# A change to a kernel

A Trainium2 kernel in raw Bass. Each change is traced through the code before it is run; then its result is given, and at the end why.

## The inputs

From the reference program:

~~~python
D_MODEL = 1024
BATCH = 1
SEQ = 512
DEPTH = 1
A_HEADS = 8
A_HEAD_DIM = 128
A_WIDTH = A_HEADS * A_HEAD_DIM
IDX_HEADS = 8
IDX_DIM = 64
TOPK_MAX = 256
Q_BLOCK = 64
B_HEADS = 8
B_KEY_DIM = 128
B_VAL_DIM = 128
B_QK_WIDTH = B_HEADS * B_KEY_DIM
B_V_WIDTH = B_HEADS * B_VAL_DIM
CONV_WIDTH = 4
CHUNK = 64
ROPE_THETA = 500000.0
ROPE_FRACTION = 4
EPS = 1e-6
SPLIT_SIZES = (A_WIDTH, A_WIDTH, A_WIDTH, A_WIDTH,
               IDX_HEADS * IDX_DIM, IDX_DIM, IDX_HEADS,
               B_QK_WIDTH, B_QK_WIDTH, B_V_WIDTH, B_V_WIDTH, B_HEADS, B_HEADS,
               D_MODEL, D_MODEL)
D_IN = 4 * A_WIDTH + IDX_HEADS * IDX_DIM + IDX_DIM + IDX_HEADS + 2 * B_QK_WIDTH + 2 * B_V_WIDTH + 2 * B_HEADS + 2 * D_MODEL
kernel_name = "hybrid_dsa_gdn_gated_merge_block"
_drawn_inputs = setup_inputs
def setup_inputs(seed: int = 0) -> dict:
    key = jax.random.key(seed)
    ks = jax.random.split(key, 20)
    nrm = jax.random.normal
    d = D_MODEL
    conv_ch = 2 * B_QK_WIDTH + B_V_WIDTH
    dt = jnp.exp(jax.random.uniform(ks[10], (DEPTH, B_HEADS), minval=np.log(1e-3), maxval=np.log(1e-1)))
    return {
        "x": nrm(ks[0], (BATCH, SEQ, d), jnp.float32),
        "c": nrm(ks[1], (BATCH, d), jnp.float32),
        "positions": (jnp.arange(SEQ, dtype=jnp.int32)[None, :]
                      + jax.random.randint(ks[2], (BATCH, 1), 0, 1024, dtype=jnp.int32)),
        "w_ada": nrm(ks[3], (DEPTH, d, 3 * d), jnp.float32) * (0.5 * d ** -0.5),
        "b_ada": nrm(ks[4], (DEPTH, 3 * d), jnp.float32) * 0.01,
        "pre_norm_gain": 1.0 + 0.05 * nrm(ks[5], (DEPTH, d), jnp.float32),
        "post_norm_gain": 1.0 + 0.05 * nrm(ks[6], (DEPTH, d), jnp.float32),
        "w_in": nrm(ks[7], (DEPTH, d, D_IN), jnp.float32) * d ** -0.5,
        "idx_k_ln_gain": 1.0 + 0.05 * nrm(ks[8], (DEPTH, IDX_DIM), jnp.float32),
        "idx_k_ln_bias": 0.02 * nrm(ks[9], (DEPTH, IDX_DIM), jnp.float32),
        "dn_conv_w": nrm(ks[11], (DEPTH, CONV_WIDTH, conv_ch), jnp.float32) * CONV_WIDTH ** -0.5,
        "dn_a_log": jnp.log(jax.random.uniform(ks[12], (DEPTH, B_HEADS), minval=1.0, maxval=16.0)),
        "dn_dt_bias": dt + jnp.log(-jnp.expm1(-dt)),
        "dn_norm_gain": 1.0 + 0.05 * nrm(ks[13], (DEPTH, B_VAL_DIM), jnp.float32),
        "w_a_out": nrm(ks[14], (DEPTH, A_WIDTH, d), jnp.float32) * A_WIDTH ** -0.5,
        "w_b_out": nrm(ks[15], (DEPTH, B_V_WIDTH, d), jnp.float32) * B_V_WIDTH ** -0.5,
        "w_o": nrm(ks[16], (DEPTH, d, d), jnp.float32) * d ** -0.5,
    }
def setup_inputs(seed=0):
    import zlib
    import numpy as np
    out = dict(_drawn_inputs(seed))
    spreads = {}
    factors = {'b_ada': 3.62, 'idx_k_ln_gain': 4.176, 'idx_k_ln_bias': 6.978, 'dn_norm_gain': 2.752}
    for name, (base, spread) in spreads.items():
        noise = np.random.default_rng([zlib.crc32(name.encode()), seed]).standard_normal(out[name].shape)
        drawn = base * np.exp(spread * noise) if base else spread * noise
        out[name] = __import__('jax').numpy.asarray(drawn.astype(out[name].dtype))
    for name, factor in factors.items():
        out[name] = (out[name] * factor).astype(out[name].dtype)
    return out
~~~

## The kernel

This version passes the check below. Parts that the changes do not touch are left out, as marked.

~~~python
from contextlib import ExitStack
import numpy as np
import concourse.bass as bass
from concourse import mybir
ALU = mybir.AluOpType
ACT = mybir.ActivationFunctionType
AX_X = mybir.AxisListType.X
F32 = mybir.dt.float32
F32R = mybir.dt.float32r
BF16 = mybir.dt.bfloat16
I32 = mybir.dt.int32
P = 128
D = 1024
S = 512
KT = D // P
NT = S // P
HEADS = 8
HD = 128
IDX_HEADS, IDX_DIM = 8, 64
TOPK = min(256, S // 4)
CONV = 4
# ... lines 22 to 40 left out
SUB = 16
R_CONV, R_GAIN, R_BADA, R_C = 0, CONV * 24, CONV * 24 + 8, CONV * 24 + 24
R2_LNG, R2_LNB, R2_NG = 0, 1, 2
RING = 4
# ... lines 45 to 73 left out
def constants():
# ... lines 75 to 86 left out
    cols = np.zeros((P, 4 + SUB * SUB), np.float32)
    for n, (rot, group) in enumerate(((HD // 4, P), (IDX_DIM // 4, IDX_DIM))):
        half = rot // 2
# ... lines 90 to 95 left out
class Steps:
    def __init__(self, sem, steps):
        self.sem, self.steps, self.made = sem, list(steps), 0
        assert len(set(self.steps)) == len(self.steps)
    def at(self, step, h=0):
        return self.sem, h * len(self.steps) + (self.steps.index(step) + 1)
    def inc(self, step):
        assert self.steps[self.made % len(self.steps)] == step, (step, self.steps[self.made % len(self.steps)])
        self.made += 1
        return self.sem, 1
# ... lines 106 to 110 left out
def program(nc, ctx, x, c, positions, w_ada, b_ada, pre_gain, post_gain, w_in, ln_gain, ln_bias, conv_w, a_log,
            dt_bias, norm_gain, w_a_out, w_b_out, w_o, cst_in, cols_in, out):
    cursor = [-(-nc.sbuf_base // 64) * 64]
    def place(name, shape, dt=F32, at=None):
        size = int(np.prod(shape[1:])) * (2 if dt == BF16 else 4)
        size = -(-size // 64) * 64
        if at is None:
            at = cursor[0]
            cursor[0] += size
        assert at + size <= nc.sbuf_usable_end, (name, at + size, nc.sbuf_usable_end)
        where[name] = at
        return nc.alloc_sbuf_tensor_at(name, list(shape), dt, offset=at)
# ... lines 123 to 125 left out
    cols = place("cols", [P, 4 + SUB * SUB])
    pcol = place("pcol", [P, 2, P])
    small_cols = place("small_cols", [P, 64])
# ... lines 129 to 132 left out
    eps_k = place("eps_k", [P, 4])
# ... lines 134 to 137 left out
    h_hi = place("h_hi", [P, KT, S], F32R)
    h_lo = place("h_lo", [P, KT, S], F32R)
# ... lines 140 to 142 left out
    base = cursor[0]
# ... lines 144 to 183 left out
    zero = place("zero", [P, 4 * NT * (P // SUB) * (SUB * P + SUB) // P], at=where["kd"])
# ... lines 185 to 201 left out
    th_b = place("th_b", [P, S], at=where["score"])
    ysum = [place("ysum0", [P, S], at=where["tab_sin"]), place("ysum1", [P, S], at=where["tab_cos"])]
    gate = place("gate", [P, D], at=where["binv"])
    ada = [place("ada0", [P, D], at=where["diag"]), place("ada1", [P, D], at=where["tz"] + ROW)]
    x_res = place("x_res", [P, NT, D], at=where["h_hi"])
    out_sb = place("out_sb", [P, NT, D], at=where["h_lo"])
# ... lines 208 to 214 stand in the diff
    pos_i = place("pos_i", [P, S], I32, at=where["w_hi"])
    pos_f = place("pos_f", [P, S], at=where["w_hi"] + S * 4)
    prow = place("prow", [P, P], at=where["w_hi"] + 2 * S * 4)
    prow2 = place("prow2", [3, P], at=where["w_hi"] + 2 * S * 4 + P * 4)
    gc_dram = nc.dram_tensor("gc_rows", (HEADS, S), F32).ap()
    STEP = SUB * P + SUB
# ... lines 221 to 223 left out
    ps = ctx.enter_context(nc.psum_tensor("ps", [P, 8, S], F32))
    def bank(b):
        return ps[:, b, :]
    def tiles(ap):
        return ap.rearrange("p (i f) -> p i f", i=NT)
    ident, triu, ones = cst[:, C_ID, :], cst[:, C_TRIU, :], cst[:, C_ONES, :]
    def over_tiles(block):
        return cst[:, block:block + 1, :].to_broadcast([P, NT, P])
    G, GC, GL, BETA, EGC, EKD, EGL, NBEGC, HBETA, TMP, NBETA = range(11)
    SS, RK, RK2, LCOL, VCOL, KCOL, SSQ, RQ = range(8)
    def gh(slot, h, n=P):
        v = gsc[:, slot, :, h:h + 1]
        return v.to_broadcast([P, NT, n]) if n > 1 else v
# ... lines 237 to 242 left out
    def per_tile(ap, n=P):
        return ap.unsqueeze(2).to_broadcast([P, NT, n])
    def pcol_at(n, h):
        return pcol[:, 0, n + h:n + h + 1]
    def blk(i):
        return slice(i * P, (i + 1) * P)
    def upper(i):
        return slice(i * P + 64, (i + 1) * P)
    def keys(qt):
        return slice(SO[qt], SO[qt] + (qt + 1) * P)
    def sem(name):
# ... lines 254 to 261 stand in the diff
    s_raw = [sem(f"weights_loaded{s}") for s in range(RING)]
    s_gct, s_zero = sem("decay_rows_stored"), sem("inverse_tiles_zeroed")
    s_low = [sem(f"key_decay_loaded{h}") for h in range(HEADS)]
    s_pb = sem("query_decay_loaded")
    s_lst = [sem(f"lower_stored{h}") for h in range(HEADS)]
    s_blk = [sem("lower_blocks_loaded0"), sem("lower_blocks_loaded1")]
    s_inv = [sem("inverse_stored0"), sem("inverse_stored1")]
# ... lines 269 to 284 stand in the diff
                                    "gc", "dkd", "nbeta", "hbeta", "nbegc", "kx", "ksh", "kss", "kcc", "kE", "kO"])
    small_pool = steps("small_pool", ["ms", "rstd"])
    iq_act = steps("iq_act", ["q"])
    iq_dve = steps("iq_dve", ["sh", "ss", "ad"])
    iq_pool = steps("iq_pool", ["cc"])
    LOGITS = [(hd, qt) for hd in range(IDX_HEADS) for qt in (1, 2, 3)]
    logit_pe = steps("logit_pe", [f"l{hd}_{qt}" for hd, qt in LOGITS])
    logit_act = steps("logit_act", [f"r{hd}_{qt}" for hd, qt in LOGITS])
    logit_dve = steps("logit_dve", [f"s{hd}_{qt}" for hd, qt in LOGITS]
# ... lines 294 to 314 left out
    solve_pe = steps("solve_pe", ["kT", "Z16", "dU16", "Z32", "T16", "dU32", "qk", "Z64", "ssq", "T32", "dU64", "vT"])
    solve_act = steps("solve_act", ["kd", "T16", "T32", "ssq", "vb"])
# ... lines 317 to 320 left out
    scan_pool = steps("scan_pool", ["r2", "ms", "ms2", "rs", "f"])
# ... lines 322 to 327 left out
    attend_act = steps("attend_act", ["Vt", "e0", "e1", "e2", "e3", "pc0", "pc1", "pc2", "pc3", "hi"])
    attend_dve = steps("attend_dve", ["m0", "m1", "m2", "m3", "nb", "rc", "p0", "p1", "p2", "p3", "oa", "lo"])
# ... lines 330 to 335 left out
    norm_pool = steps("norm_pool", [f"{a}{t}" for t in range(NT) for a in ("ms", "rs")])
# ... lines 337 to 351 left out
    def _(sp):
        sp.dma_start(prow[R_CONV:R_CONV + 96, :], conv_w.rearrange("w (m p) -> (w m) p", p=P)).then_inc(s_rows, 16)
        sp.dma_start(prow[R_GAIN:R_GAIN + 8, :], pre_gain.rearrange("(m p) -> m p", p=P)).then_inc(s_rows, 16)
        sp.dma_start(prow[R_BADA:R_BADA + 16, :], b_ada[0:2 * D].rearrange("(m p) -> m p", p=P)).then_inc(s_rows, 16)
        sp.dma_start(prow[R_C:R_C + 8, :], c.rearrange("a (m p) -> (a m) p", p=P)).then_inc(s_rows, 16)
        sp.dma_start(cst[:, 0:1, :], cst_in[:, 0:1, :]).then_inc(s_rows, 16)
# ... lines 358 to 371 stand in the diff
            sp.dma_start(x_sb[:, i, :], x[blk(i), :]).then_inc(s_x[i], 16)
        for k in range(4, KT - 1):
            conditioning(k)
        sp.dma_start(cst[:, 1:, :], cst_in[:, 1:, :]).then_inc(s_cst, 16)
        sp.dma_start(small_cols[:, 48:56], a_log.rearrange("(a n) -> a n", a=1).to_broadcast([P, 8])).then_inc(s_sc, 16)
        sp.dma_start(small_cols[:, 56:64], dt_bias.rearrange("(a n) -> a n", a=1).to_broadcast([P, 8])).then_inc(s_sc, 16)
# ... lines 378 to 385 left out
        def load(q):
# ... lines 387 to 393 left out
            if q >= RING:
                sp.wait_ge(lo_made, q - RING + 1)
            sp.dma_start(raw[:, q % RING, :, :], src).then_inc(s_raw[q % RING], 16)
        def clear():
            sp.wait_ge(*pro_pool.at("zero"))
            for n in range(2):
                sp.dma_start(inv_dram[n].rearrange("(p f) -> p f", p=P), zero[:]).then_inc(s_zero, 16)
        def key_decay(h):
            sp.dma_start(L[:, h].rearrange("p i f -> p (i f)"), gc_dram[h:h + 1, :].to_broadcast([P, S])).then_inc(s_low[h], 16)
        def query_decay(h):
            if h >= 1:
                sp.wait_ge(*q_pool.at("qe", h - 1))
            sp.dma_start(P_b[:], gc_dram[h:h + 1, :].to_broadcast([P, S])).then_inc(s_pb, 16)
# ... lines 407 to 436 left out
        def gate_weights(k):
            if k == 0:
                sp.wait_ge(*attend_pe.at("pv", HEADS - 1))
                sp.wait_ge(*attend_dve.at("lo", HEADS - 1))
            if k >= 2:
                sp.wait_ge(*gate_dve.at(f"g{k - 2}"))
            sp.dma_start(ada[k % 2][:], w_ada[k * P:(k + 1) * P, 2 * D:3 * D]).then_inc(s_gada[k % 2], 16)
        def gate_rows():
            sp.wait_ge(*gate_dve.at(f"g{KT - 1}"))
            sp.dma_start(ada[0][:], b_ada[2 * D:3 * D].rearrange("(a n) -> a n", a=1).to_broadcast([P, D])).then_inc(s_bc, 16)
            sp.dma_start(ada[1][:], post_gain.rearrange("(a n) -> a n", a=1).to_broadcast([P, D])).then_inc(s_bc, 16)
# ... lines 448 to 451 left out
        for r in range(-13, N_ROUNDS + 8):
# ... lines 453 to 479 left out
            if r == R_MIX[7] + 6:
                unit_ready(sp, "GB", KT - 1)
                sp.dma_start(x_res[:], x.rearrange("(i p) d -> p i d", p=P)).then_inc(s_xres, 16)
        for t in range(NT):
            sp.wait_ge(*norm_dve.at(f"x{t}"))
            sp.dma_start(out[t * P:(t + 1) * P, :], out_sb[:, t, :]).then_inc(s_out, 16)
        sp.wait_ge(s_out, 16 * NT)
    @block.tensor
    def _(pe):
        def project(q, rhs_hi, rhs_lo, ks, m=P):
            slot, out_ap = q % RING, ps[0:m, q % PROJ_BANKS, :]
# ... lines 491 to 499 left out
        def h_rhs(k):
            return h_hi[:, k, :]
        def hl_rhs(k):
            return h_lo[:, k, :]
        def part(r):
            q, quarter = r // 4 + 2, r % 4
            kind = UNITS[q][0]
            if quarter == 0 and q >= PROJ_BANKS:
                take_wait(pe, q - PROJ_BANKS)
            ks = range(2 * quarter, 2 * quarter + 2)
            if kind == "BO":
                if quarter == 0 and UNITS[q][1] == 0:
                    pe.wait_ge(*scan_dve.at("olo", HEADS - 1))
                project(q, lambda k: ob_hi[:, k, :], lambda k: ob_lo[:, k, :], ks)
            elif kind == "AO":
                if UNITS[q][1] == 0:
                    for k in ks:
                        pe.wait_ge(*attend_dve.at("lo", k))
# ... lines 518 to 523 stand in the diff
            for k in ks:
                pe.wait_ge(s_ada[k], 16)
                for n in range(4):
                    mm = pe.matmul(bank(2 + n), cb[:, k, :], w_ada_sb[:, k, n * S:(n + 1) * S], start=(k == 0),
                                   stop=(k == KT - 1))
            return mm
        pe.wait_ge(*pro_dve.at("cb"))
# ... lines 531 to 556 stand in the diff
                for i in range(NT):
                    mm = pe.transpose(ps[:, 6, i * P:i * P + N_SMALL], smT[0:N_SMALL, blk(i)], ident[0:N_SMALL, 0:N_SMALL])
                mm.then_inc(*small_pe.inc("smT"))
            elif r == 6:
                pe.wait_ge(*small_dve.at("g"))
                g_all = gsc[:, G, :, :].rearrange("p i h -> p (i h)")
                pe.matmul(ps[:, 6, 0:NT * HEADS], triu, g_all, start=True, stop=True).then_inc(*small_pe.inc("gc"))
                pe.matmul(ps[:, 6, NT * HEADS:2 * NT * HEADS], ones, g_all, start=True, stop=True).then_inc(
                    *small_pe.inc("gl"))
                for i in range(NT):
                    mm = pe.matmul(ps[0:HEADS, 7, blk(i)], gsc[:, G, i, :], triu, start=True, stop=True)
                mm.then_inc(*small_pe.inc("gcT"))
                pe.wait_ge(*small_dve.at("kd1"))
                for i in range(NT):
                    mm = pe.transpose(ps[:, 5, blk(i)], kdup[:, i, :], ident)
                mm.then_inc(*small_pe.inc("kT"))
        def logits(r):
            for m, (hd, qt) in enumerate(LOGITS):
# ... lines 575 to 581 left out
                if m >= 2:
                    pe.wait_ge(*logit_act.at("r{}_{}".format(*LOGITS[m - 2])))
                n = (qt + 1) * P
                pe.matmul(ps[:, 6 + m % 2, 0:n], iq[:, hd // 2, blk(qt)], kpad[:, hd % 2, 0:n], start=True,
                          stop=True).then_inc(*logit_pe.inc(f"l{hd}_{qt}"))
        def gram(h):
# ... lines 588 to 594 left out
            for i in range(NT):
                mm = pe.matmul(ps[:, 5, blk(i)], kraw[:, h, blk(i)], kraw[:, h, blk(i)], start=True, stop=True)
            mm.then_inc(*gram_pe.inc("gram"))
        def solve(h, rel):
# ... lines 599 to 641 left out
            elif rel == 9:
# ... lines 643 to 652 left out
                mm.then_inc(*solve_pe.inc("ssq"))
# ... lines 654 to 658 left out
            elif rel == 12:
# ... lines 660 to 665 left out
                pe.wait_ge(*solve_act.at("ssq", h))
# ... lines 667 to 669 left out
        def scan(h, rel):
# ... lines 671 to 679 left out
            elif rel in (18, 21, 24):
                i = (rel - 15) // 3
                pe.wait_ge(*scan_dve.at(f"st{i - 1}", h))
                pe.matmul(ps[:, 7, P:2 * P], kraw[:, h, blk(i)], state[:, (i - 1) % 2, :], start=True, stop=True).then_inc(
# ... lines 684 to 712 left out
        def attend(h, rel):
            qk = qk2[h % 2]
            if rel == 0:
# ... lines 716 to 720 left out
                for i in range(NT):
                    mm = pe.transpose(ps[:, 5, blk(i)], vT[:, blk(i)], ident)
                mm.then_inc(*attend_pe.inc("Vt"))
            elif rel in (1, 2):
# ... lines 725 to 734 left out
                for qt in (0, 1) if rel == 1 else (2, 3):
                    n = (qt + 1) * P
                    pe.matmul(ps[:, SB[qt], 0:n], qk[:, 0, blk(qt)], qk[:, 1, 0:n], start=True, stop=True).then_inc(
                        *attend_pe.inc(f"s{qt}"))
            elif rel in (5, 6):
                for kt in (0, 1) if rel == 5 else (2, 3):
                    for qt in range(kt, NT):
                        if kt == 0:
                            pe.wait_ge(*attend_dve.at(f"p{qt}", h))
                        mm = pe.transpose(ps[:, SB[kt], blk(qt)], prob[:, SO[qt] + kt * P:SO[qt] + (kt + 1) * P], ident)
# ... lines 745 to 750 left out
                                   stop=(kt == NT - 1), skip_group_check=True)
                mm.then_inc(*attend_pe.inc("pv"))
        def gate_sum():
            pe.wait_ge(*gate_dve.at(f"g{KT - 1}"))
            pe.wait_ge(*attend_act.at("pc3", HEADS - 1))
            for n in range(2):
# ... lines 757 to 762 stand in the diff
                solve(h, r - R_DELTA[h])
            for h in range(HEADS):
                attend(h, r - R_ATT[h])
            for h in range(HEADS):
                if r == R_GRAM[h]:
                    gram(h)
            small(r)
# ... lines 770 to 776 stand in the diff
            pair = slice(1, 3) if g % 2 == 0 else slice(0, 4, 3)
            pe.wait_ge(hi_made, Q_OUT + 2 * g + 2)
            pe.wait_ge(lo_made, Q_OUT + 2 * g + 2)
            if g == 0:
                order = ([(t, k) for t in (1, 2, 3) for k in range(KT - 1)] + [(t, KT - 1) for t in (1, 2, 3)]
                         + [(0, k) for k in range(KT)])
# ... lines 783 to 786 left out
            for t, k in order:
# ... lines 788 to 791 left out
                pe.matmul(o_ap, y_hi[k][:, blk(t)], w_hi[:, pair, k, :], start=(k == 0), stop=False)
                pe.matmul(o_ap, y_hi[k][:, blk(t)], w_lo[:, pair, k, :], start=False, stop=False)
                mm = pe.matmul(o_ap, y_lo[k][:, blk(t)], w_hi[:, pair, k, :], start=False, stop=(k == KT - 1))
# ... lines 795 to 797 left out
                mm.then_inc(unit_done, 2)
    @block.scalar
    def _(act):
        def split(q, n=P):
            slot = q % RING
            act.wait_ge(s_raw[slot], (q // RING + 1) * 16 + (16 if slot == 0 else 0))
# ... lines 804 to 809 stand in the diff
        for i in range(NT):
            act.wait_ge(s_x[i], 16)
            if i > 0:
# ... lines 813 to 831 stand in the diff
        def small(r):
            if r == 0:
                unit_ready(act, "S", 0)
                act.activation(smT[0:N_SMALL, :], ps[0:N_SMALL, 0, :], ACT.Copy).then_inc(*small_act.inc("smT"))
            elif r == 1:
                act.wait_ge(*small_dve.at("sm"))
                act.activation(gsc[:, TMP, :, :], sm[:, :, SM_BETA:SM_BETA + HEADS], ACT.Tanh, scale=0.5).then_inc(
                    *small_act.inc("tanh"))
                act.wait_ge(*small_dve.at("az"))
                act.activation(gsc[:, EGC, :, :], gsc[:, EKD, :, :], ACT.Exp, scale=-1.0).then_inc(*small_act.inc("ab"))
                act.wait_ge(s_sc, 32)
                act.activation(small_cols[:, 48:56], small_cols[:, 48:56], ACT.Exp).then_inc(*small_act.inc("na"))
# ... lines 844 to 846 left out
            elif r == 6:
                act.wait_ge(*small_pe.at("gcT"))
                act.activation(gcT[:], ps[0:HEADS, 7, :], ACT.Copy).then_inc(*small_act.inc("gcT"))
# ... lines 850 to 853 left out
        def index_rows(r):
            for n in range(4):
                if r == ends_at("I", n):
                    unit_ready(act, "I", n)
                    act.wait_ge(s_zero, 2 * 16)
                    act.activation(iq[:, n, :], bank(unit_bank("I", n)), ACT.Copy).then_inc(*iq_act.inc("q"))
            for m, (hd, qt) in enumerate(LOGITS):
                if r != ends_at("I", hd // 2) + 4 + m % 6 // 2:
                    continue
                act.wait_ge(*logit_pe.at(f"l{hd}_{qt}"))
                if m >= 2:
                    act.wait_ge(*logit_dve.at("s{}_{}".format(*LOGITS[m - 2])))
                n = (qt + 1) * P
                act.activation(relu[:, m % 2, 0:n], ps[:, 6 + m % 2, 0:n], ACT.Relu, scale=IDX_DIM ** -0.5).then_inc(
                    *logit_act.inc(f"r{hd}_{qt}"))
        def merge_gate(n):
            unit_ready(act, "GA", n)
            act.activation(th[:, n, :], bank(unit_bank("GA", n)), ACT.Tanh, scale=0.5).then_inc(*ga_act.inc("t"))
        def key(h, rel):
            if rel == 0:
                unit_ready(act, "K", h)
                act.activation(kraw[:, h, :], bank(unit_bank("K", h)), ACT.Copy, scale=pcol_at(R_CONV + 3 * 24 + 8, h)).then_inc(
                    *key_act.inc("tap"))
            elif rel == 2:
# ... lines 878 to 882 left out
                act.activation(tz[:, 1, :], kraw[:, h, :], ACT.Tanh, scale=0.5).then_inc(*key_act.inc("tanh"))
# ... lines 884 to 893 left out
        def rows(h, rel):
            if rel == 4:
# ... lines 896 to 901 left out
                act.activation(yq[:], bank(unit_bank("Q", h)), ACT.Copy, scale=pcol_at(R_CONV + 3 * 24, h)).then_inc(
                    *q_act.inc("tap"))
            elif rel == 6:
# ... lines 905 to 907 left out
                act.activation(tz[:, 0, :], yq[:], ACT.Tanh, scale=0.5).then_inc(*q_act.inc("tanh"))
            elif rel == 8:
# ... lines 910 to 912 left out
                act.activation(yv[:], bank(unit_bank("V", h)), ACT.Copy, scale=pcol_at(R_CONV + 3 * 24 + 16, h)).then_inc(
                    *v_act.inc("tap"))
            elif rel == 10:
                act.wait_ge(*v_dve.at("3", h))
                act.wait_ge(*q_dve.at("s", h))
                act.activation(tz[:, 0, :], yv[:], ACT.Tanh, scale=0.5).then_inc(*v_act.inc("tanh"))
            elif rel == 12:
# ... lines 920 to 923 left out
                act.activation(tz[:, 1, :], bank(unit_bank("Z", h)), ACT.Tanh, scale=0.5).then_inc(*z_act.inc("tanh"))
        def solve(h, rel):
# ... lines 926 to 932 left out
            elif rel == 5:
                act.wait_ge(*solve_pe.at("T16", h))
                act.activation(T[:], tiles(bank(4)), ACT.Copy).then_inc(*solve_act.inc("T16"))
            elif rel == 10:
                act.wait_ge(*solve_pe.at("T32", h))
                act.activation(T[:], tiles(bank(4)), ACT.Copy).then_inc(*solve_act.inc("T32"))
                act.wait_ge(*solve_pe.at("ssq", h))
                act.activation(kst[:, SSQ, h, :], ps[:, 5, 0:NT], ACT.Copy).then_inc(*solve_act.inc("ssq"))
# ... lines 941 to 948 left out
        def scan(h, rel):
            if rel in (17, 20, 23, 26):
                i = (rel - 17) // 3
                act.wait_ge(*scan_pe.at(f"O{i}", h))
                act.activation(o_tok[:, i, :], ps[:, 6, P:2 * P], ACT.Copy).then_inc(*scan_act.inc(f"o{i}"))
# ... lines 954 to 965 left out
            elif rel == 30:
                act.wait_ge(*scan_dve.at("og", h))
                act.activation(ob_hi[:, h, :], obt[:], ACT.Copy).then_inc(*scan_act.inc("ohi"))
        def attention_rows(h, r):
            if r == ends_at("AQ", h):
# ... lines 971 to 978 left out
                act.activation(qk2[h % 2][:, 0, :], bank(unit_bank("AQ", h)), ACT.Copy).then_inc(*aq_act.inc("c"))
            if r == ends_at("AK", h):
                unit_ready(act, "AK", h)
                act.activation(qk2[h % 2][:, 1, :], bank(unit_bank("AK", h)), ACT.Copy).then_inc(*ak_act.inc("c"))
            if r == ends_at("AV", h):
# ... lines 984 to 988 left out
                act.activation(vT[:], bank(unit_bank("AV", h)), ACT.Copy).then_inc(*av_act.inc("c"))
            if r == ends_at("AZ", h):
# ... lines 991 to 995 left out
                act.activation(za[:], bank(unit_bank("AZ", h)), ACT.Tanh, scale=0.5).then_inc(*az_act.inc("c"))
        SB = (3, 4, 6, 7)
        def attend(h, rel):
            if rel == 0:
# ... lines 1000 to 1002 left out
                act.activation(Vt[:].rearrange("p i f -> p (i f)"), bank(5), ACT.Copy).then_inc(*attend_act.inc("Vt"))
            elif rel == 3:
                act.wait_ge(*attend_dve.at("nb", h))
                for qt in range(NT):
                    act.activation(prob[:, keys(qt)], prob[:, keys(qt)], ACT.Exp, bias=amx[:, 1, qt:qt + 1],
                                   scale=HD ** -0.5, accum_out=amx[:, 2, qt:qt + 1]).then_inc(*attend_act.inc(f"e{qt}"))
            elif rel in (6, 7):
                for kt in (0, 1) if rel == 6 else (2, 3):
# ... lines 1011 to 1013 left out
                    act.activation(probT[:, PO[kt]:PO[kt] + S - kt * P], ps[:, SB[kt], kt * P:S], ACT.Copy).then_inc(
                        *attend_act.inc(f"pc{kt}"))
            elif rel == 9:
# ... lines 1017 to 1019 left out
                act.activation(oa_hi[h][:], oat[:], ACT.Copy).then_inc(*attend_act.inc("hi"))
        def mix(m, r):
            if r == ends_at("GB", m):
# ... lines 1023 to 1027 left out
                act.activation(th_b[:], bank(unit_bank("GB", m)), ACT.Tanh, scale=0.5).then_inc(*mix_act.inc("tb"))
            if r == ends_at("AO", m):
# ... lines 1030 to 1032 left out
                act.activation(y_hi[m][:], ysum[0][:], ACT.Copy, scale=0.5).then_inc(*mix_act.inc("yhi"))
        def inverse(b, rel):
            if rel == -4:
                if b == 1:
                    act.wait_ge(s_inv[0], 2 * 16)
                act.activation(binv[:, 1], cols[:, 4:].rearrange("p (i j) -> p i j", i=SUB), ACT.Copy).then_inc(
                    *inv_act.inc("T"))
            elif rel == SUB // 2:
                act.wait_ge(*inv_dve.at(f"r{SUB - 1}", b))
                act.activation(binv[:, 2], binv[:, 1].rearrange("p i j -> p j i"), ACT.Copy).then_inc(*inv_act.inc("U"))
        for r in range(N_ROUNDS):
# ... lines 1044 to 1066 left out
            if r % 4 == 1 and RING <= r // 4 + 4 < len(UNITS):
                split(r // 4 + 4)
        mix(KT - 1, N_ROUNDS)
        for q in range(Q_OUT + 2, Q_OUT + 8):
            split(q)
        for t in range(NT):
            act.wait_ge(*norm_pe.at(f"t{t}"))
            act.activation(oscr[:, t, :], ps[:, 2 * t:2 * t + 2, :], ACT.Square,
                           accum_out=small_cols[:, t:t + 1]).then_inc(*norm_act.inc(f"sq{t}"))
    @block.gpsimd
    def _(pool):
        def split(q, n=P):
            slot = q % RING
            pool.wait_ge(hi_made, q + 1)
            if q >= RING:
                pool.wait_ge(unit_done, q - RING + 1)
            pool.tensor_tensor(w_lo[:, slot, :, 0:n], raw[:, slot, :, 0:n], w_hi[:, slot, :, 0:n].bitcast(F32),
                               ALU.subtract).then_inc(lo_made, 1)
        pool.memset(nhalf[:], -0.5).then_inc(*pro_pool.inc("half"))
        pool.memset(eps_k[:], 4.0 * EPS).then_inc(*pro_pool.inc("eps_k"))
        pool.wait_ge(*pro_pool.at("eps_k"))
        for i in range(NT):
            pool.wait_ge(*pro_act.at(f"ssq{i}"))
        pool.tensor_scalar(small_cols[:, 4:8], small_cols[:, 0:4], 1.0 / D, EPS, ALU.mult, ALU.add).then_inc(
            *pro_pool.inc("ms"))
        pool.wait_ge(*pro_pool.at("ms"))
        pool.tensor_tensor(small_cols[:, 4:8], small_cols[:, 4:8], nhalf[:, 0:4], ALU.pow).then_inc(*pro_pool.inc("rstd"))
        pool.wait_ge(*pro_act.at("cos"))
# ... lines 1095 to 1109 stand in the diff
        pool.wait_ge(*pro_pool.at("kpadE"))
        pool.memset(kpad[0:64, 1, :], 0.0).then_inc(*pro_pool.inc("kpadO"))
        pool.wait_ge(*pro_pool.at("kpadO"))
        pool.memset(zero[:], 0.0).then_inc(*pro_pool.inc("zero"))
        def small(r):
            if r == 1:
                pool.wait_ge(*small_dve.at("var"))
                pool.tensor_scalar(small_cols[:, 40:44], small_cols[:, 36:40], 1.0 / IDX_DIM, EPS, ALU.mult, ALU.add).then_inc(
                    *small_pool.inc("ms"))
                pool.wait_ge(*small_pool.at("ms"))
                pool.tensor_tensor(small_cols[:, 40:44], small_cols[:, 40:44], nhalf[:, 0:4], ALU.pow).then_inc(
                    *small_pool.inc("rstd"))
# ... lines 1122 to 1128 left out
        def up_decay(h):
# ... lines 1130 to 1132 left out
            pool.tensor_tensor(Dup[:], tiles(P_b[:]), gh(GC, h, P), ALU.subtract).then_inc(*up_pool.inc("y"))
# ... lines 1134 to 1141 left out
        def query(h, rel):
            if rel == 8:
                pool.wait_ge(*q_dve.at("s", h))
                if h >= 1:
                    pool.wait_ge(*solve_pe.at("ssq", h - 1))
# ... lines 1147 to 1151 left out
            elif rel == 11:
                pool.wait_ge(*solve_act.at("ssq", h))
                pool.tensor_tensor(kst[:, RQ, h, :], kst[:, SSQ, h, :], eps_k[:], ALU.add).then_inc(*q_pool.inc("eps"))
                pool.wait_ge(*q_pool.at("eps", h))
                pool.tensor_tensor(kst[:, RQ, h, :], kst[:, RQ, h, :], nhalf[:, 0:NT], ALU.pow).then_inc(*q_pool.inc("rq"))
        def scan(h):
# ... lines 1158 to 1162 left out
            pool.tensor_tensor(f, f, fo[:, h, 0, :], ALU.mult).then_inc(*scan_pool.inc("ms"))
            pool.wait_ge(*scan_pool.at("ms", h))
# ... lines 1165 to 1169 left out
        def rope(h):
            pool.wait_ge(*rope_dve.at("sh", h))
            pool.tensor_tensor(qk2[h % 2][0:32, :, :], qk2[h % 2][0:32, :, :],
                               tab_cos[0:32, 0:1, :].to_broadcast([32, 2, S]), ALU.mult).then_inc(*rope_pool.inc("cc"))
        for r in range(N_ROUNDS):
# ... lines 1175 to 1190 left out
            if r % 4 == 1 and RING <= r // 4 + 4 < len(UNITS):
                split(r // 4 + 4)
        for q in range(Q_OUT + 2, Q_OUT + 8):
            split(q)
        for t in range(NT):
            pool.wait_ge(*norm_act.at(f"sq{t}"))
            pool.tensor_scalar(small_cols[:, 8 + t:9 + t], small_cols[:, t:t + 1], 1.0 / D, EPS, ALU.mult,
                               ALU.add).then_inc(*norm_pool.inc(f"ms{t}"))
            pool.wait_ge(*norm_pool.at(f"ms{t}"))
            pool.tensor_tensor(small_cols[:, 8 + t:9 + t], small_cols[:, 8 + t:9 + t], nhalf[:, 0:1], ALU.pow).then_inc(
                *norm_pool.inc(f"rs{t}"))
    @block.vector
    def _(dve):
        dve.wait_ge(*pro_pe.at("rowsT"))
        dve.tensor_copy(pcol[:, 0, :], ps[:, 7, 0:P]).then_inc(*pro_dve.inc("pcol"))
        dve.wait_ge(*pro_dve.at("pcol"))
        dve.tensor_copy(cb[:], pcol[:, 0, R_C:R_C + KT].unsqueeze(2).to_broadcast([P, KT, P])).then_inc(*pro_dve.inc("cb"))
# ... lines 1208 to 1214 stand in the diff
                *pro_dve.inc(name))
        dve.wait_ge(*pro_dve.at("angI"))
        magic = 1.5 * 2.0 ** 23
        dve.tensor_scalar(turns, ang, 1.0 / (2 * np.pi), magic, ALU.mult, ALU.add).then_inc(*pro_dve.inc("turns"))
        dve.wait_ge(*pro_dve.at("turns"))
        dve.tensor_scalar(turns, turns, magic, None, ALU.subtract).then_inc(*pro_dve.inc("whole"))
# ... lines 1221 to 1240 left out
        dve.wait_ge(*pro_pe.at("rows2T"))
        dve.tensor_copy(pcol[:, 1, 0:3], ps[:, 7, P:P + 3]).then_inc(*pro_dve.inc("pcol2"))
        dve.wait_ge(*pro_dve.at("pcol2"))
        dve.tensor_scalar(small_cols[:, 44:45], pcol[:, 1, R2_NG:R2_NG + 1], 0.5, None, ALU.mult).then_inc(
            *pro_dve.inc("hgain"))
        dve.wait_ge(*pro_pool.at("rstd"))
# ... lines 1247 to 1280 stand in the diff
                dve.wait_ge(*small_pe.at("smT"))
                dve.tensor_copy(sm[:], tiles(bank(6))[:, :, 0:N_SMALL]).then_inc(*small_dve.inc("sm"))
                dve.wait_ge(*small_dve.at("sm"))
                dve.tensor_reduce(small_cols[:, 32:36], sm[:, :, 0:IDX_DIM], AX_X, ALU.add).then_inc(*small_dve.inc("mu"))
                dve.wait_ge(*small_dve.at("mu"))
                dve.tensor_scalar(small_cols[:, 32:36], small_cols[:, 32:36], 1.0 / IDX_DIM, None, ALU.mult).then_inc(
                    *small_dve.inc("mus"))
                dve.wait_ge(*small_dve.at("mus"))
                dve.tensor_tensor(cent[:], sm[:, :, 0:IDX_DIM], per_tile(small_cols[:, 32:36], IDX_DIM),
                                  ALU.subtract).then_inc(*small_dve.inc("cent"))
# ... lines 1291 to 1293 left out
                dve.tensor_reduce(small_cols[:, 36:40], csq[:], AX_X, ALU.add).then_inc(*small_dve.inc("var"))
                dve.tensor_scalar(sm[:, :, SM_IW:SM_IW + IDX_HEADS], sm[:, :, SM_IW:SM_IW + IDX_HEADS], IDX_HEADS ** -0.5,
                                  None, ALU.mult).then_inc(*small_dve.inc("iw"))
                dve.wait_ge(s_sc, 32)
                dve.tensor_tensor(gsc[:, G, :, :], sm[:, :, SM_DECAY:SM_DECAY + HEADS],
                                  small_cols[:, 56:64].unsqueeze(1).to_broadcast([P, NT, HEADS]), ALU.add).then_inc(
# ... lines 1300 to 1303 left out
            elif r == 2:
                dve.wait_ge(*small_pool.at("rstd"))
                for n in range(2):
                    dve.tensor_tensor(kdup[:, :, n * IDX_DIM:(n + 1) * IDX_DIM], cent[:],
                                      per_tile(small_cols[:, 40:44], IDX_DIM), ALU.mult).then_inc(*small_dve.inc(f"kd{n}"))
# ... lines 1309 to 1313 left out
            elif r == 3:
# ... lines 1315 to 1319 left out
                dve.scalar_tensor_tensor(out=gsc[:, G, :, :], in0=gsc[:, G, :, :], scalar=-1.0,
                                         in1=small_cols[:, 48:56].unsqueeze(1).to_broadcast([P, NT, HEADS]), op0=ALU.mult,
                                         op1=ALU.mult).then_inc(*small_dve.inc("g"))
            elif r == 6:
# ... lines 1324 to 1327 left out
                dve.tensor_tensor(gsc[:, TMP, :, :], gsc[:, GL, :, :], gsc[:, GC, :, :], ALU.subtract).then_inc(
# ... lines 1329 to 1337 left out
            elif r == 9:
# ... lines 1339 to 1347 left out
                dve.wait_ge(*pro_pool.at("kpadO"))
                dve.tensor_tensor(kpad[0:64, 0, :], kx[0:64, :], ksw[0:64, :], ALU.add).then_inc(*small_dve.inc("kE"))
                dve.tensor_tensor(kpad[64:P, 1, :], kx[64:P, :], ksw[64:P, :], ALU.add).then_inc(*small_dve.inc("kO"))
        def index_rows(r):
# ... lines 1352 to 1361 left out
            for m, (hd, qt) in enumerate(LOGITS):
# ... lines 1363 to 1366 left out
                dve.wait_ge(*logit_act.at(f"r{hd}_{qt}"))
                if hd == 0:
                    ins = dve.tensor_scalar(score[:, keys(qt)], relu[:, m % 2, 0:n], w, None, ALU.mult)
                else:
                    dve.wait_ge(*logit_dve.at(f"s{hd - 1}_{qt}"))
                    ins = dve.scalar_tensor_tensor(out=score[:, keys(qt)], in0=relu[:, m % 2, 0:n], scalar=w,
                                                   in1=score[:, keys(qt)], op0=ALU.mult, op1=ALU.add)
                ins.then_inc(*logit_dve.inc(f"s{hd}_{qt}"))
# ... lines 1375 to 1451 left out
        def solve(h, rel):
            par = h % 2
            if rel in (1, 5):
                s, mask = ((16, C_M16), (32, C_M32))[rel // 5]
                dve.wait_ge(*solve_pe.at(f"Z{s}", h))
                dve.tensor_tensor(Zs[:], tiles(bank(3)), over_tiles(mask), ALU.mult).then_inc(*solve_dve.inc(f"Z{s}"))
            elif rel in (3, 7):
# ... lines 1459 to 1462 left out
                dve.tensor_tensor(U[:, par], U[:, par], tiles(bank(3)), ALU.add).then_inc(*solve_dve.inc(f"U{s}"))
# ... lines 1464 to 1575 left out
        def gate_rows(r):
# ... lines 1577 to 1587 left out
            if r == R_MIX[1] + 6 * KT + 10:
                dve.wait_ge(*gate_pe.at("gate"))
                dve.wait_ge(s_bc, 32)
                for n in range(2):
                    half = slice(n * S, (n + 1) * S)
# ... lines 1593 to 1647 left out
        add(name, a if name in ("c", "positions") else a[0])
# ... lines 1649 to 1654 left out
~~~

## The check

Each version is built for the chip and then run in the instruction-level simulator with its race detector on. The run must end, and the outputs must be finite and agree with the reference within bounds. A version can fail by a data race, a semaphore race, a deadlock, NaN or inf, wrong values, a read of memory that it has not written, or a refusal by the build. The simulator fills memory that was never written with NaN and refuses most reads of bytes that still belong to an earlier tile. The race detector takes semaphore waits and drains, with what follows from them, as order. Queue order serves between TensorE's matmuls and transposes, except in the row-tile case below; on another engine it does not order a compute instruction's write after an earlier compute instruction's read, whatever the distance. It also counts as data races, when nothing orders them, two engines on one PSUM bank and 32-partition quadrant, reads included; two matmuls from different row tiles of one tiling mode into one bank and quadrant; and two Pool instructions in which different Q7 cores both read or both write the same 16 partitions, the cores being counted from each operand's start partition. A wait on an engine's compute instruction covers its earlier compute instructions. Most reads of SBUF or PSUM bytes last written under another tensor's name are refused, padding included.

## Change 1, to the kernel above

~~~diff
--- before.py
+++ after.py
@@ -208,7 +208,7 @@
     oscr = place("oscr", [P, NT, 2, S], at=where["kraw"])
     w_ada_sb = place("w_ada_sb", [P, KT, 2 * D], at=base)
     x_sb = place("x_sb", [P, NT, D], at=base + KT * 2 * D * 4)
-    scratch16 = place("scratch16", [P, 16, P], at=base + KT * 2 * D * 4)
+    scratch16 = place("scratch16", [P, 16, P], at=base)
     xT = place("xT", [P, KT, S], at=base + KT * 2 * D * 4 + NT * D * 4)
     cb = place("cb", [P, KT, P], at=base + KT * 2 * D * 4 + NT * D * 4 + KT * S * 4)
     rp = place("rp", [P, 4, 2 * S], at=where["w_lo"])
@@ -254,8 +254,8 @@
         return ctx.enter_context(nc.semaphore(name))
     def steps(name, names):
         return Steps(sem(name), names)
-    s_rows, s_rows2, s_cst, s_pos, s_sc, s_bc, s_xres, s_out = (sem(n) for n in (
-        "rows_loaded", "rows2_loaded", "constants_loaded", "positions_loaded", "scalars_loaded", "gate_rows_loaded",
+    s_rows, s_rows2, s_cst, s_cols, s_pos, s_sc, s_bc, s_xres, s_out = (sem(n) for n in (
+        "rows_loaded", "rows2_loaded", "constants_loaded", "columns_loaded", "positions_loaded", "scalars_loaded", "gate_rows_loaded",
         "residual_loaded", "output_stored"))
     s_x = [sem(f"x_loaded{i}") for i in range(NT)]
     s_ada = [sem(f"w_ada_loaded{k}") for k in range(KT)]
@@ -269,16 +269,15 @@
     s_T, s_U = sem("T_loaded"), [sem("U_loaded0"), sem("U_loaded1")]
     s_gada = [sem("gate_weights_loaded0"), sem("gate_weights_loaded1")]
     hi_made, lo_made, unit_done = sem("hi_made"), sem("lo_made"), sem("unit_done")
-    pro_pe = steps("pro_pe", ["rowsT", "rows2T"] + [f"x{k}" for k in range(KT)] + ["mod"])
-    pro_act = steps("pro_act", [f"ssq{i}" for i in range(NT)] + ["sinA", "sinI", "cos"] + [f"x{k}" for k in range(1, KT, 2)]
-                    + [f"hi{k}" for k in range(KT)])
+    pro_pe = steps("pro_pe", ["rowsT", "rows2T", "mod"] + [f"x{k}" for k in range(KT)])
+    pro_act = steps("pro_act", [f"ssq{i}" for i in range(NT)] + ["sinA", "sinI", "cos"]
+                    + [f"{a}{k}" for n in range(0, KT, 2) for a, k in (("hi", n), ("h", n + 1), ("hi", n + 1))])
     pro_dve = steps("pro_dve", ["pcol", "cb", "posf", "angA", "angI", "turns", "whole", "r1", "r2", "r3", "rc",
                                 "wrap", "rc2", "clamp", "clampc", "pcol2", "hgain"]
-                    + [f"xn{i}" for i in range(NT)] + [f"x{k}" for k in range(0, KT, 2)]
-                    + [f"{a}{k}" for n in range(0, KT, 2) for a, k in (
-                        ("shift", n), ("scale", n), ("mb", n), ("scg", n), ("h", n), ("shift", n + 1), ("scale", n + 1),
-                        ("mb", n + 1), ("scg", n + 1), ("h", n + 1), ("lo", n))])
-    pro_pool = steps("pro_pool", ["half", "eps_k", "ms", "rstd", "lo1", "lo3", "lo5", "lo7", "kpadE", "kpadO", "zero"])
+                    + [f"xn{i}" for i in range(NT)] + [f"{a}{k}" for k in range(4) for a in ("shift", "scale")] + ["mb0", "scg0"]
+                    + ["h0", "lo0", "shift4", "scale4", "lo1", "shift5", "scale5", "h2", "lo2", "shift6", "scale6", "lo3",
+                       "shift7", "scale7", "mb1", "scg1", "h4", "lo4", "lo5", "h6", "lo6", "lo7"])
+    pro_pool = steps("pro_pool", ["half", "eps_k", "ms", "rstd", "kpadE", "kpadO", "zero"])
     small_pe = steps("small_pe", ["smT", "gc", "gl", "gcT", "kT"])
     small_act = steps("small_act", ["smT", "tanh", "ab", "na", "ln", "gcT", "egc", "egl", "ekd"])
     small_dve = steps("small_dve", ["sm", "mu", "mus", "cent", "csq", "var", "iw", "z", "az", "kd0", "kd1", "beta", "sp1", "sp", "g",
@@ -358,14 +357,14 @@
         def conditioning(k):
             sp.dma_start(w_ada_sb[:, k, :], w_ada[k * P:(k + 1) * P, 0:2 * D]).then_inc(s_ada[k], 16)
         conditioning(0)
+        sp.dma_start(pos_i[:], positions.to_broadcast([P, S])).then_inc(s_pos, 16)
+        sp.dma_start(cols[:], cols_in).then_inc(s_cols, 16)
         conditioning(1)
         for r, v in ((R2_LNG, ln_gain), (R2_LNB, ln_bias)):
             for n in range(2):
                 sp.dma_start(prow2[r:r + 1, n * IDX_DIM:(n + 1) * IDX_DIM],
                              v.rearrange("(a n) -> a n", a=1)).then_inc(s_rows2, 16)
         sp.dma_start(prow2[R2_NG:R2_NG + 1, :], norm_gain.rearrange("(a n) -> a n", a=1)).then_inc(s_rows2, 16)
-        sp.dma_start(pos_i[:], positions.to_broadcast([P, S])).then_inc(s_pos, 16)
-        sp.dma_start(cols[:], cols_in).then_inc(s_cst, 16)
         conditioning(2)
         conditioning(3)
         for i in range(NT):
@@ -518,6 +517,7 @@
                 project(q, lambda k: oa_hi[k][:], lambda k: oa_lo[k][:], ks)
             else:
                 project(q, h_rhs, hl_rhs, ks)
+        X_BANK = [6, 7, 2, 4]
         pe.wait_ge(s_rows, 16 * 5)
         pe.transpose(ps[:, 7, 0:P], prow[:], ident).then_inc(*pro_pe.inc("rowsT"))
         def condition(ks):
@@ -531,26 +531,32 @@
         condition(range(2))
         pe.wait_ge(s_rows2, 16 * 5)
         pe.transpose(ps[:, 7, P:P + 3], prow2[:], ident[0:3, 0:3]).then_inc(*pro_pe.inc("rows2T"))
-        condition(range(2, 6))
-        XB = [0, 1, 6, 7]
-        for k in range(KT):
+        condition(range(2, KT)).then_inc(*pro_pe.inc("mod"))
+        def turn(k):
             if k == 0:
                 pe.wait_ge(*pro_dve.at(f"xn{NT - 1}"))
                 pe.wait_ge(*pro_dve.at("pcol2"))
-            if k >= 4:
-                pe.wait_ge(*(pro_dve if k % 2 == 0 else pro_act).at(f"x{k - 4}"))
+            elif k in (2, 3):
+                pe.wait_ge(*pro_dve.at("scale3"))
+            elif k >= 4:
+                pe.wait_ge(*(pro_act if k % 2 else pro_dve).at(f"h{k - 4}"))
             for i in range(NT):
-                mm = pe.transpose(ps[:, XB[k % 4], blk(i)], x_sb[:, i, blk(k)], ident)
+                mm = pe.transpose(ps[:, X_BANK[k % 4], blk(i)], x_sb[:, i, blk(k)], ident)
             mm.then_inc(*pro_pe.inc(f"x{k}"))
-        condition(range(6, KT)).then_inc(*pro_pe.inc("mod"))
-        pe.wait_ge(*pro_dve.at("x6"))
-        for _ in range(3):
-            pe.matmul(bank(6), cb[:, KT - 1, :], w_ada_sb[:, KT - 1, 0:S], start=True, stop=True)
+        turn(0)
+        turn(1)
+        pe.wait_ge(s_cst, 16)
+        for _ in range(2):
+            pe.matmul(bank(0), cb[:, KT - 1, :], w_ada_sb[:, KT - 1, 0:S], start=True, stop=True)
+        turn(2)
+        turn(3)
         for k in range(KT):
             pe.wait_ge(*pro_act.at(f"hi{k}"))
-            pe.wait_ge(*(pro_pool if k % 2 else pro_dve).at(f"lo{k}"))
+            pe.wait_ge(*pro_dve.at(f"lo{k}"))
             project(0, h_rhs, hl_rhs, [k], N_SMALL)
             project(1, h_rhs, hl_rhs, [k])
+            if k + 4 < KT:
+                turn(k + 4)
         def small(r):
             if r == 0:
                 pe.wait_ge(*small_act.at("smT"))
@@ -757,6 +763,7 @@
                 mm = pe.matmul(bank(3 + n), ones, gate[:, n * S:(n + 1) * S], start=True, stop=True)
             mm.then_inc(*gate_pe.inc("gate"))
         for r in range(N_ROUNDS):
+            part(r)
             for h in range(HEADS):
                 scan(h, r - R_DELTA[h])
             for h in range(HEADS):
@@ -770,7 +777,6 @@
             logits(r)
             if r == R_MIX[1] + 6 * KT + 2:
                 gate_sum()
-            part(r)
         pe.wait_ge(*mix_act.at("yhi", KT - 2))
         pe.wait_ge(*mix_dve.at("ylo", KT - 2))
         for g in range(4):
@@ -804,6 +810,7 @@
             if q == 0:
                 act.wait_ge(*pro_act.at("cos"))
                 act.wait_ge(*pro_act.at("sinI"))
+                act.wait_ge(*pro_dve.at("pcol2"))
             if q >= RING:
                 act.wait_ge(unit_done, q - RING + 1)
             act.activation(w_hi[:, slot, :, 0:n], raw[:, slot, :, 0:n], ACT.Copy).then_inc(hi_made, 1)
@@ -813,19 +820,23 @@
                 act.wait_ge(*pro_act.at(f"ssq{i - 1}"))
             act.activation(xT[:, 0:2, :], x_sb[:, i, :].rearrange("p (a b) -> p a b", a=2), ACT.Square,
                            accum_out=small_cols[:, i:i + 1]).then_inc(*pro_act.inc(f"ssq{i}"))
-        act.wait_ge(s_cst, 32)
+        act.wait_ge(s_cols, 16)
         act.wait_ge(*pro_dve.at("clampc"))
         for t, name in ((0, "sinA"), (1, "sinI")):
             act.activation(tab_sin[:, t, :], rp[:, 2, t * S:(t + 1) * S], ACT.Sin, scale=cols[:, 2 + t:3 + t]).then_inc(
                 *pro_act.inc(name))
         act.activation(tab_cos[:].rearrange("p a b -> p (a b)"), rp[:, 3, :], ACT.Sin).then_inc(*pro_act.inc("cos"))
-        for k in range(1, KT, 2):
-            act.wait_ge(*pro_pe.at(f"x{k}"))
-            act.activation(xT[:, k, :], ps[:, [0, 1, 6, 7][k % 4], :], ACT.Copy).then_inc(*pro_act.inc(f"x{k}"))
         split(0, N_SMALL)
         split(1)
         for k in range(KT):
-            act.wait_ge(*pro_dve.at(f"h{k}"))
+            if k % 2 == 0:
+                act.wait_ge(*pro_dve.at(f"h{k}"))
+            else:
+                act.wait_ge(*pro_pe.at(f"x{k}"))
+                act.wait_ge(*pro_dve.at(f"scg{k // 4}"))
+                act.activation(xT[:, k, :], ps[:, [6, 7, 2, 4][k % 4], :], ACT.Identity, bias=small_cols[:, 8 + k:9 + k],
+                               scale=small_cols[:, 24 + k:25 + k]).then_inc(*pro_act.inc(f"h{k}"))
+                act.wait_ge(*pro_act.at(f"h{k}"))
             act.activation(h_hi[:, k, :], xT[:, k, :], ACT.Copy).then_inc(*pro_act.inc(f"hi{k}"))
             if k % 4 == 3:
                 split(2 + k // 4)
@@ -1095,15 +1106,11 @@
         pool.wait_ge(*pro_act.at("sinI"))
         split(0, N_SMALL)
         split(1)
-        for k in range(1, KT, 2):
-            pool.wait_ge(*pro_act.at(f"hi{k}"))
-            pool.tensor_tensor(h_lo[:, k, :], xT[:, k, :], h_hi[:, k, :].bitcast(F32), ALU.subtract).then_inc(
-                *pro_pool.inc(f"lo{k}"))
-            if k % 4 == 3:
-                split(2 + k // 4)
+        pool.wait_ge(s_cst, 16)
+        pool.wait_ge(*pro_dve.at("lo7"))
+        for q in range(2, RING):
+            split(q)
         pool.wait_ge(*pro_pe.at("mod"))
-        pool.wait_ge(*pro_pool.at("lo7"))
-        pool.wait_ge(*pro_dve.at("lo6"))
         pool.wait_ge(*pro_act.at("hi7"))
         pool.wait_ge(lo_made, RING)
         pool.memset(kpad[64:P, 0, :], 0.0).then_inc(*pro_pool.inc("kpadE"))
@@ -1208,7 +1215,7 @@
         dve.wait_ge(s_pos, 16)
         dve.tensor_copy(pos_f[:], pos_i[:]).then_inc(*pro_dve.inc("posf"))
         dve.wait_ge(*pro_dve.at("posf"))
-        dve.wait_ge(s_cst, 32)
+        dve.wait_ge(s_cols, 16)
         ang, turns, r, rc = (rp[:, n, :] for n in range(4))
         for t, name in ((0, "angA"), (1, "angI")):
             dve.tensor_scalar(rp[:, 0, t * S:(t + 1) * S], pos_f[:], cols[:, t:t + 1], None, ALU.mult).then_inc(
@@ -1247,34 +1254,40 @@
         for i in range(NT):
             dve.tensor_scalar(x_sb[:, i, :], x_sb[:, i, :], small_cols[:, 4 + i:5 + i], None, ALU.mult).then_inc(
                 *pro_dve.inc(f"xn{i}"))
-        for k in range(0, KT, 2):
-            dve.wait_ge(*pro_pe.at(f"x{k}"))
-            if k == 0:
-                dve.wait_ge(*pro_act.at("ssq3"))
-            dve.tensor_copy(xT[:, k, :], ps[:, [0, 1, 6, 7][k % 4], :]).then_inc(*pro_dve.inc(f"x{k}"))
         dve.wait_ge(*pro_pe.at("mod"))
+        dve.wait_ge(*pro_act.at("ssq3"))
+        dve.wait_ge(s_cst, 16)
         mod = small_cols[:, 8:24].rearrange("p (a k) -> p a k", a=2)
         mod_bias = pcol[:, 0, R_BADA:R_BADA + 16].rearrange("p (a k) -> p a k", a=2)
-        for k in range(KT):
+        def extract(k):
             for a, name in enumerate(("shift", "scale")):
                 b = 8 * a + k
                 dve.tensor_tensor_reduce(scratch16[:, b, :], ps[:, 2 + b // 4, blk(b % 4)], ident, 1.0, 0.0, ALU.mult, ALU.add,
                                          small_cols[:, 8 + b:9 + b]).then_inc(*pro_dve.inc(f"{name}{k}"))
-            dve.wait_ge(*pro_dve.at(f"scale{k}"))
-            dve.tensor_tensor(mod[:, :, k:k + 1], mod[:, :, k:k + 1], mod_bias[:, :, k:k + 1], ALU.add).then_inc(
-                *pro_dve.inc(f"mb{k}"))
-            dve.wait_ge(*pro_dve.at(f"mb{k}"))
-            dve.scalar_tensor_tensor(out=small_cols[:, 24 + k:25 + k], in0=small_cols[:, 16 + k:17 + k], scalar=1.0,
-                                     in1=pcol[:, 0, R_GAIN + k:R_GAIN + k + 1], op0=ALU.add, op1=ALU.mult).then_inc(
-                *pro_dve.inc(f"scg{k}"))
-            dve.wait_ge(*pro_dve.at(f"scg{k}"))
-            dve.wait_ge(*(pro_dve if k % 2 == 0 else pro_act).at(f"x{k}"))
-            dve.tensor_scalar(xT[:, k, :], xT[:, k, :], small_cols[:, 24 + k:25 + k], small_cols[:, 8 + k:9 + k],
-                              ALU.mult, ALU.add).then_inc(*pro_dve.inc(f"h{k}"))
-            if k % 2 == 1:
-                dve.wait_ge(*pro_act.at(f"hi{k - 1}"))
-                dve.tensor_tensor(h_lo[:, k - 1, :], xT[:, k - 1, :], h_hi[:, k - 1, :].bitcast(F32),
-                                  ALU.subtract).then_inc(*pro_dve.inc(f"lo{k - 1}"))
+        def scales(n):
+            part = slice(4 * n, 4 * n + 4)
+            dve.wait_ge(*pro_dve.at(f"scale{4 * n + 3}"))
+            dve.tensor_tensor(mod[:, :, part], mod[:, :, part], mod_bias[:, :, part], ALU.add).then_inc(*pro_dve.inc(f"mb{n}"))
+            dve.wait_ge(*pro_dve.at(f"mb{n}"))
+            dve.scalar_tensor_tensor(out=small_cols[:, 24 + 4 * n:28 + 4 * n], in0=mod[:, 1, part], scalar=1.0,
+                                     in1=pcol[:, 0, R_GAIN + 4 * n:R_GAIN + 4 * n + 4], op0=ALU.add, op1=ALU.mult).then_inc(
+                *pro_dve.inc(f"scg{n}"))
+            dve.wait_ge(*pro_dve.at(f"scg{n}"))
+        for k in range(4):
+            extract(k)
+        scales(0)
+        for k in range(KT):
+            if k == 4:
+                scales(1)
+            if k % 2 == 0:
+                dve.wait_ge(*pro_pe.at(f"x{k}"))
+                dve.tensor_scalar(xT[:, k, :], ps[:, [6, 7, 2, 4][k % 4], :], small_cols[:, 24 + k:25 + k],
+                                  small_cols[:, 8 + k:9 + k], ALU.mult, ALU.add).then_inc(*pro_dve.inc(f"h{k}"))
+            dve.wait_ge(*pro_act.at(f"hi{k}"))
+            dve.tensor_tensor(h_lo[:, k, :], xT[:, k, :], h_hi[:, k, :].bitcast(F32), ALU.subtract).then_inc(
+                *pro_dve.inc(f"lo{k}"))
+            if k < 4:
+                extract(4 + k)
         swap_idx = [(i + 8) % 16 if i < 16 else i for i in range(32)]
         def small(r):
             if r == 1:
~~~

### Trace

1. The hunks in order.
   - `scratch16` moves from the `x_sb` address to `base`.
   - `s_cols` is split off `s_cst`.
   - The step lists of `pro_pe`, `pro_act`, `pro_dve` and `pro_pool` are rewritten.
   - The `pos_i` and `cols` DMAs are issued earlier.
   - PE defines `X_BANK = [6, 7, 2, 4]`, finishes all conditioning before the x transposes, moves the dummy matmuls to bank 0 and interleaves `turn(k + 4)` with units 0 and 1.
   - `part(r)` becomes first in a PE round; before it was last.
   - ACT `split(0)` gains a `pcol2` wait, and ACT makes the odd h tiles from PSUM.
   - Pool loses its `lo` work and splits units 2 and 3 after `lo7`.
   - DVE reads even tiles from PSUM, batches the scales by four and makes every `lo`.

2. Step lists against code.
   - PE issues rowsT, rows2T, mod, x0..x3, then x4..x7 in the k loop. This matches the list.
   - ACT issues hi0, h1, hi1, hi2, h3, hi3 and so on. This matches the comprehension `("hi", n), ("h", n + 1), ("hi", n + 1)`.
   - DVE after xn3: shift0, scale0 .. shift3, scale3, mb0, scg0. Trip 0 gives h0, lo0, shift4, scale4. Trip 1 gives lo1, shift5, scale5. Trip 2 gives h2, lo2, shift6, scale6. Trip 3 gives lo3, shift7, scale7. Trip 4 gives mb1, scg1, h4, lo4; then lo5, h6, lo6, lo7. It equals the list, so the assertion in `inc` holds.

3. `scratch16` is 16·128·4 = 8192 bytes at `base`, exactly `w_ada_sb[:, 0, :]` (2·1024·4 = 8192). Can PE still be reading that row? DVE starts extracting after `dve.wait_ge(*pro_pe.at("mod"))`, and mod is on the last conditioning matmul. The dummy matmuls read row KT-1, at byte 57344, clear of scratch. Nothing printed reads `scratch16` back. The move is in fact needed, since turns 4..7 read `x_sb` while extraction runs.

4. Banks 2 and 4.
   - `extract(k)` reads bank `2 + b // 4`. For k = 0..3, b = 0..3 gives bank 2 and b = 8..11 gives bank 4. For k = 4..7 the banks are 3 and 5.
   - `turn(2)` and `turn(3)` write banks 2 and 4 after `scale3`, so the reads have ended.
   - `extract(4 + k)` then touches only banks 3 and 5, while PE writes 6, 7, 2, 4, 0, 1. No bank is shared.

5. Banks 6 and 7.
   - Is the `rows2T` write to bank 7 clear of the `pcol` read? PE waited for `cb`, which follows `pcol`.
   - `turn(0)` waits for `pcol2`, and that wait also stands before `turn(1)` on bank 7.
   - Reuse: turn 4 (bank 6) waits DVE h0; turn 5 (bank 7) ACT h1; turn 6 (bank 2) DVE h2; turn 7 (bank 4) ACT h3. The expression `(pro_act if k % 2 else pro_dve)` names the actual reader in each case.

6. The dummy matmuls write bank 0, then unit 0 writes bank 0. Both are PE. The Trainium skill's PSUM page says matmuls complete in program order, and a `first_mm` matmul clears only the bits of its own bank and quadrants. Transposes in other banks leave accumulation in banks 0 and 1 alone.

7. `xT` scratch use. The ACT Square passes write `xT[:, 0:2, :]`. DVE h0 writes tile 0 after waiting `ssq3`. ACT h1 writes tile 1 without its own wait on ssq3, but it waits `scg0`, which DVE makes after `wait_ge(*pro_act.at("ssq3"))`. That orders it.

8. Scalars. `scales(0)` waits `scale3`, then mb0, then scg0, each by semaphore before the next same-engine use. The Trainium skill's Vector engine page warns that a per-partition scalar is read stale without such a wait; here `dve.wait_ge(*pro_dve.at(f"scg{n}"))` closes it. ACT waits `scg{k // 4}`: scg0 for 1 and 3, scg1 for 5 and 7. `scales(1)` waits scale7, issued on trip 3. ACT Identity with pointer bias and scale computes the same affine, and the ScalarE table page allows both per-partition operands.

9. The split of h. For even k, `hi{k}` waits DVE h{k} and `lo{k}` waits hi{k}. For odd k, ACT waits its own h{k} before hi{k}, and DVE waits hi{k}. PE waits both before `project`. All edges are explicit.

10. Removed waits. ACT no longer waits x1 before `split`, whose slot 1 (bytes 4096..8191 of `w_hi`) holds `prow` and `prow2`. The added `act.wait_ge(*pro_dve.at("pcol2"))` follows rows2T, so both transposes have read them. `pos_i` and `pos_f` in slot 0 are covered through `clampc` and `cos`. Pool writes `w_lo` over `rp` only after `cos` and `hi_made`. Before its memsets Pool holds lo7 and hi7; hi7 follows x7 on PE, which covers the dummy reads and all of `x_sb`.

11. Semaphore totals. `s_cst` now receives one 16 and `s_cols` one 16. Printed waits ask for 16 of each. ACT's later read `cols[:, 4:]` follows its `s_cols` wait. PE, Pool and DVE each wait `s_cst`. `ident` arrives under `s_rows`, waited by PE and reaching DVE through mod.

12. Is there a cycle in the prologue?
    - PE turns 0 and 1 need xn3. Turn 2 needs scale3, which needs only mod, ssq3 and the constants.
    - h0 needs x0 and scg0; hi0 follows; lo0 follows; PE k = 0 then issues x4.
    - DVE trip 4 needs x4, already reachable; trip 6 needs x6, issued after lo2. ACT k = 7 needs x7, issued after lo3 and h3.
    - ACT `split(2)` sits after hi3 and needs a raw DMA. Pool's `split(2)` waits lo7 but no PE project of units 0 and 1 needs it. The chain runs forward.

13. `part(r)` first.
    - At r = 0 it starts unit 2. If it uses bank 2, that bank was last read by h6, covered by PE's wait on lo7. If PROJ_BANKS is smaller, `take_wait` guards it.
    - In a middle round a unit starts at 4(q-2). With three banks the unit it displaces ended nine rounds earlier, leaving slack for its taker. Splits are made seven rounds ahead: unit 6 at r = 16 is split at r = 9.
    - Does the BO wait on `olo` of head 7, or AO's on `attend_dve` `lo`, ever need PE work of the same round? The round tables are left out, so this stays open.
    - Coverage: a wait on `unit_done` no longer covers that round's solve or scan. The printed readers carry waits of their own (`solve_pe`, `attend_pe`, `scan_pe`); the overwrite guards for `vT` and `qk2` are in lines left out.

14. Weighing. The printed prologue is ordered at every changed access. The riskiest new access is turn 2 or 3 overwriting the modulation banks, closed by `pe.wait_ge(*pro_dve.at("scale3"))` and the 2/4 against 3/5 bank split. The remaining doubt is the moved `part(r)`, where a same-round dependency would deadlock or a lost cover would race; no printed line shows either. A pass is expected.

Verdict before the run: it passes the check (chance of passing: 77 in 100).

### Result

The version passed the check.

## Why change 1 passed

A near version failed with a data race:

~~~text
RaceCondition: Single-core race (core 0)
WRITE(w_hi_65) without proper synchronization with prior op READ(prow2_168) which is PE instruction #10, but this WRITE is only synchronized with PE instructions through #1.
Prior Instruction I-569 :  PE Matmult wait:S[rows2_loaded]>=80 out=[dt.float32@ps_set+3712:[[4096, 128], [1, 3]]] in=[dt.float32@cst_49_set:[[1152, 3], [1, 3]], dt.float32@prow2_168_set:[[128, 3], [1, 128]]] start_tensor_calc=True stop_tensor_calc=True is_transpose=True tile_size=(32, 128) tile_position=(0, 0)  update:S[pro_pe]++1
[cut]
~~~

From that version to this one:

~~~diff
--- before.py
+++ after.py
@@ -811,4 +811,5 @@
                 act.wait_ge(*pro_act.at("cos"))
                 act.wait_ge(*pro_act.at("sinI"))
+                act.wait_ge(*pro_dve.at("pcol2"))
             if q >= RING:
                 act.wait_ge(unit_done, q - RING + 1)
~~~

The easiest break is `split(1)` on ACT. `prow2` lies at `where["w_hi"] + 2 * S * 4 + P * 4`, byte 4608 of `w_hi`, inside slot 1 (4096 to 8191, if a slot is KT·P four-byte words). The old ACT code reached its splits only after `pro_pe.at(f"x{k}")` for odd k, and those steps follow rows2T on PE. The change deletes that loop.

The near version lacks only `act.wait_ge(*pro_dve.at("pcol2"))`. Its message names the WRITE of `w_hi_65` against PE #10, the transpose that reads `prow2_168` and increments `pro_pe`. Counting agrees: rowsT is #1, `condition(range(2))` makes 2·4 = 8 matmuls, #2 to #9, and rows2T is #10. ACT was ordered through #1 only, because `clampc` follows DVE's wait on rowsT. The write is likely that of `split(1)`.

With the line, DVE waits `pro_pe.at("rows2T")`, copies and increments `pcol2`, and ACT waits for that, so #10 has completed. The rule comes from the message and the check: a write needs semaphore order after another engine's read. The Trainium skill's overview likewise calls unsynchronised access by independent engines a real hazard.

The trace in hindsight. The forecast was right. Step 10 decided it: it listed the lost x1 wait, placed `prow2` in slot 1 and closed it with `pcol2`. Step 12 is false in "which needs only mod, ssq3 and the constants": `scale3` also queues on DVE behind the waits on `s_pos`, `s_cols`, rows2T and the Pool `rstd`. All can be met before turn 2, so no cycle follows. Steps 10 and 13 rest partly on left-out lines: the `w_hi` shape, and the round tables, `PROJ_BANKS` and the `vT` and `qk2` guards. The pass settles, for the checker, step 13's doubts about a same-round deadlock and lost cover; a chip run is not run.

To carry over. When a change removes an engine's waits ahead of a write into a buffer that overlays start-up rows, list every reader of those bytes on other engines and find the wait that still orders each before the write.
